# A change to a kernel

A Trainium2 kernel in raw Bass. Each change is traced through the code before it is run; then its result is given, and at the end why.

## The inputs

From the reference program:

~~~python
D_MODEL = 1024
BATCH = 1
SEQ = 128
DEPTH = 2
DEC_BATCH = 1
DEC_SEQ = 512
PAST_LEN = 128
GRID_W = 64
HEAD_DIM = 64
H_NA = 6
H_DN = 4
H_DF = 6
W_NA = H_NA * HEAD_DIM
W_DN = H_DN * HEAD_DIM
W_DF = H_DF * HEAD_DIM
DF_QK = HEAD_DIM // 2
WIN_R = 8
WIN_C = 16
QCB = 16
KCB = 32
CONV_K = 5
CHUNK = 64
Q_BLOCK = 128
D_FF = 2816
N_EXPERTS = 8
TOP_K = 2
MOE_FF = 1408
N_DENSE = (DEPTH + 1) // 2
N_MOE = DEPTH // 2
ALPHA = (2 * DEPTH) ** 0.25
BETA_INIT = (8 * DEPTH) ** -0.25
LN_EPS = 1e-5
RMS_EPS = 1e-6
ROPE_BASE = 10000.0
NEG_INF = -1e30
PROJ_SIZES = (W_NA, W_NA, W_NA, 3 * W_DN, W_DN, 2 * H_DN, 2 * H_DN, W_DF, W_DF, W_DF)
P_IN = 3 * W_NA + 4 * W_DN + 4 * H_DN + 3 * W_DF
kernel_name = 'hybrid_natten_deltanet_diffattn_step'
~~~

The reference program's inputs, by name, type and shape:

~~~text
x_prompt: float32 [1, 128, 1024]
x_sample: float32 [1, 512, 1024]
cache_na_k: float32 [1, 2, 128, 6, 64]
cache_na_v: float32 [1, 2, 128, 6, 64]
cache_df_k: float32 [1, 2, 128, 6, 64]
cache_df_v: float32 [1, 2, 128, 6, 64]
state_dn: float32 [1, 2, 2, 4, 64, 64]
c: float32 [1, 1024]
c_ctx: float32 [1024]
ada_w: float32 [2, 1024, 6144]
ada_b: float32 [2, 6144]
w_in: float32 [2, 1024, 3344]
conv_dn: float32 [2, 5, 768]
a_log_dn: float32 [2, 2, 4]
dt_bias_dn: float32 [2, 2, 4]
onorm_dn: float32 [2, 64]
rpb_na: float32 [2, 6, 15, 31]
lambda_df: float32 [2, 4, 32]
subln_df: float32 [2, 64]
w_out: float32 [2, 1024, 1024]
ln1_g: float32 [2, 1024]
ln1_b: float32 [2, 1024]
ln2_g: float32 [2, 1024]
ln2_b: float32 [2, 1024]
ffn_w_gate: float32 [1, 1024, 2816]
ffn_w_up: float32 [1, 1024, 2816]
ffn_w_down: float32 [1, 2816, 1024]
router_w: float32 [1, 1024, 8]
router_b: float32 [1, 8]
moe_w_gate: float32 [1, 8, 1024, 1408]
moe_w_up: float32 [1, 8, 1024, 1408]
moe_w_down: float32 [1, 8, 1408, 1024]
~~~

## The kernel

This version passes the check below. Parts that the changes do not touch are left out, as marked.

~~~python
import math
from contextlib import ExitStack
import numpy as np
import concourse.bass as bass
from concourse import mybir
ALU = mybir.AluOpType
ACT = mybir.ActivationFunctionType
F32 = mybir.dt.float32
U32 = mybir.dt.uint32
AX = mybir.AxisListType
P = 128
D = 1024
KD = D // P
TILES = 5
TOK = TILES * P
HALF = TOK // 2
DEPTH = 2
HD = 64
H_NA, H_DN, H_DF = 6, 4, 6
W_NA, W_DN, W_DF = H_NA * HD, H_DN * HD, H_DF * HD
DFQ = HD // 2
GRID_W, ROWS = 64, 8
WIN_R, WIN_C = 8, 16
CONV_K = 5
UNIT_FF = 1408
UF = UNIT_FF // P
DENSE_UNITS, EXPERTS = 2, 8
MORE_UNITS = EXPERTS - DENSE_UNITS
ALPHA = (2 * DEPTH) ** 0.25
LN_EPS, RMS_EPS = 1e-5, 1e-6
NEG = -1e30
BANK = 512
ADA_LOADS = 6 * D // P // 2
FEAT_TILES = 18
FEAT_LOADS = FEAT_TILES // 2
TOKM_LOADS = 4
OUT_LOADS = 4
FIRST_FEAT = ADA_LOADS
FIRST_TOKM = FIRST_FEAT + FEAT_LOADS
FIRST_OUT = FIRST_TOKM + TOKM_LOADS
LOADS = FIRST_OUT + OUT_LOADS
RING = 4
RING_W = 2 * KD * P
FIXED_IN_SLOT = [sum((i + 3) % RING == s for i in range(LOADS)) for s in range(RING)]
UNIT_IN_SLOT = [len(range(s, UF, RING)) for s in range(RING)]
C_ID, C_UP, C_LO, C_ONE, C_BLK = (P * i for i in range(5))
C_KEEP = 5 * P
C_LEV = C_KEEP
NLEV = 7
C_ROPE = C_LEV + 2 * NLEV * P
C_BIAS = C_ROPE + P + 2 * 512
SHIFT_W = 63 + P
C_IOTA = C_BIAS + SHIFT_W + GRID_W
C_ALL = C_IOTA + EXPERTS
PR_SUB, PR_ON = 0, HD
PR_ALOG, PR_DTB = 2 * HD, 2 * HD + 8
PR_LAM = PR_DTB + 8
PR_RB = PR_LAM + 4 * DFQ
PR_ADAB = PR_RB + EXPERTS
PR_CONV = PR_ADAB + 6 * KD
PR_SC = PR_CONV + 6 * CONV_K
PR_RW = PR_SC + 4
PR_WAB = PR_RW + KD * EXPERTS
PR_ALL = PR_WAB + KD * 16
VT_W = 1040
NA_J = 14
UNITS_DN = 5
JOBS = TILES * (H_NA + H_DF)
SLOTS = 6
# ... lines 70 to 103 left out
    def __init__(self, eng, sem, per_layer, layer):
        self.eng, self.sem, self.per_layer, self.layer, self.n = eng, sem, per_layer, layer, 0
    def mark(self, ins):
        ins.then_inc(self.sem, 1)
        self.n += 1
        return self.n
    def after(self, n):
        self.eng.wait_ge(self.sem, self.layer * self.per_layer + n)
    def __call__(self, ins):
        self.after(self.mark(ins))
def build(nc, links_per_layer, x_in, cond_in, const_in, par_in, ln_in, ada_in, feat_in, tokm_in, out_in,
# ... lines 115 to 117 left out
    with ExitStack() as ctx:
        arena = ctx.enter_context(nc.sbuf_tensor("arena", [P, 53200], F32))
        psum = ctx.enter_context(nc.psum_tensor("psum", [P, 8 * BANK], F32))
        used = [0]
        def take(n):
            at = used[0]
            used[0] += n
            assert used[0] <= 53200, used[0]
            return arena[:, at:at + n]
        def parts(region, *sizes):
            out, at = [], 0
            for n in sizes:
                out.append(region[:, at:at + n])
                at += n
            assert at <= region.shape[1], (at, region.shape)
            return out
        def bank(b, lo=0, hi=BANK):
            return psum[:, b * BANK + lo:b * BANK + hi]
        def heads(ap, n, w=HD):
            return ap.rearrange("p (h d) -> p h d", h=n)
        keep = take(C_KEEP)
        ident, upper, lower, ones, blocks = (keep[:, i * P:(i + 1) * P] for i in range(5))
        iota8 = take(EXPERTS)
        X = take(TILES * D)
# ... lines 142 to 146 left out
        gate = take(TILES * EXPERTS)
        misc = take(720)
        ring = take(RING * RING_W)
        slot = [ring[:, s * RING_W:(s + 1) * RING_W] for s in range(RING)]
        HTO = take(KD * TOK)
        HT = HTO.rearrange("p (k t) -> p k t", k=KD)
        O = HTO.rearrange("p (t d) -> p t d", t=TILES)
        R1 = take(FEAT_TILES * TOK + TILES * VT_W)
        FT = R1[:, 0:FEAT_TILES * TOK].rearrange("p (i t) -> p i t", i=FEAT_TILES)
        VT = R1[:, FEAT_TILES * TOK:].rearrange("p (t d) -> p t d", t=TILES)
        OT = R1[:, 0:KD * TOK].rearrange("p (k t) -> p k t", k=KD)
        hid_r, acc_r, silu_r = parts(R1, UF * TOK, TILES * D, 2 * TOK)
        HID = hid_r.rearrange("p (f t) -> p f t", f=UF)
        ACC = acc_r.rearrange("p (t d) -> p t d", t=TILES)
        SG = silu_r.rearrange("p (s t) -> p s t", s=2)
        R2 = take(UF * D)
        WD = R2.rearrange("p (f d) -> p f d", f=UF)
        RL = take(4 * D)
# ... lines 165 to 168 left out
        A, AQ, E, AS, XX, XT = (b.rearrange("p (d h j) -> p d h j", d=2, h=4) for b in (bA, bAQ, bE, bS, bX, bXT))
        KV = bKV.rearrange("p (t c) -> p t c", t=TILES)
# ... lines 171 to 180 left out
        (z, zr, za, sp, gg, beta, eg, tl, cd, egb) = parts(misc, *[TILES * 8] * 10)
# ... lines 182 to 185 left out
        unused = misc[:, 712:716]
        def sem(name):
            return ctx.enter_context(nc.semaphore(name))
# ... lines 189 to 194 left out
        s_ring = [sem(f"ring_in{i}") for i in range(RING)]
        s_wd = sem("down_in")
# ... lines 197 to 204 left out
        ring_used = sem("ring_used")
# ... lines 206 to 221 left out
        s_router = sem("router_done")
        s_g = sem("hidden_gate")
        s_u = sem("hidden_up")
        s_down = sem("down_done")
        s_scond = sem("cond_silu")
        a_link = sem("act_link")
        a_ht = sem("act_ht")
# ... lines 229 to 242 left out
        a_gb = sem("act_gate_rows")
        a_sg = sem("act_hidden_silu")
        a_gsil = sem("act_gate_silu")
# ... lines 246 to 249 left out
        v_ht = sem("vec_ht")
# ... lines 251 to 274 left out
        v_hid = sem("vec_hidden")
        v_acc = sem("vec_unit_added")
        v_x2 = sem("vec_x2")
# ... lines 278 to 282 left out
        g_st = sem("pool_state_zero")
        def units_before(l):
            return DENSE_UNITS * l
        def place(l, i):
            return LOADS * l + UF * units_before(l) + i
        def unit_place(l, u, f):
            return LOADS * (l + 1) + UF * (units_before(l) + u) + f
        def fixed_slot(i):
            return (i + 3) % RING
        def fixed_landed(l, i):
            s = fixed_slot(i)
            return s_ring[s], 16 * (FIXED_IN_SLOT[s] * l + UNIT_IN_SLOT[s] * units_before(l) + i // RING + 1)
        def unit_landed(l, u, f):
            s = f % RING
            return s_ring[s], 16 * (FIXED_IN_SLOT[s] * (l + 1) + UNIT_IN_SLOT[s] * (units_before(l) + u) + f // RING + 1)
        CREDIT = 3
        def mixed_before(l, more=0):
            return TILES * l + 1 + more
        def added(U, t=0):
            return TILES * U + t + 1
        def hidden(U, f=0):
            return UF * U + f + 1
        def carry(v):
            v.memset(unused[:, 0:1], 0.0)
# ... lines 307 to 317 left out
        def job_of(it):
            return max(n for n in range(JOBS) if first_item[n] <= it)
        biased_before = [sum(j[1] == "na" and j[0] > 0 for j in jobs[:n]) for n in range(len(jobs) + 1)]
        five_before = [sum(j[0] > 0 for j in jobs[:n]) for n in range(len(jobs) + 1)]
        N_BIASED, N_FIVE = biased_before[-1], five_before[-1]
        PROMPT_JOBS = H_NA + H_DF
        LAST_PROMPT_NA, LAST_PROMPT_DF = H_NA - 1, PROMPT_JOBS - 1
        SEGMENTS = ((0, PROMPT_JOBS), (PROMPT_JOBS, JOBS))
        DN_PE_N = 2 + 2 * (NLEV - 1) + 3
        DN_V = 4 + 2 * (NLEV - 1) + 3
        DN_A = 1 + (NLEV - 2) + 1
        DN_G = 6 + (NLEV - 1)
        block = ctx.enter_context(nc.Block())
        @block.sync
        def _(sp):
# ... lines 333 to 338 left out
            with sp.Fori(0, DEPTH) as l:
                def load(src, i):
                    sp.wait_ge(ring_used, place(l, i) + 1)
                    sp.dma_start(slot[fixed_slot(i)], src).then_inc(s_ring[fixed_slot(i)], 16)
# ... lines 343 to 381 left out
                sp.wait_ge(s_st_out, 128 * (l + 1))
                sp.dma_start(RL[:, 2 * D:4 * D], ln_in[l, 0]).then_inc(s_ln, 16)
                load(out_in[l, OUT_LOADS - 1], LOADS - 1)
                sp.wait_ge(v_x1, TILES * (l + 1))
                sp.dma_start(RL[:, 2 * D:4 * D], ln_in[l, 1]).then_inc(s_ln, 16)
                with sp.Fori(0, DENSE_UNITS + MORE_UNITS * l) as u:
                    for f in range(UF):
                        sp.wait_ge(ring_used, unit_place(l, u, f) + 1)
                        if f == RING:
                            sp.dma_start(R2, down_in[units_before(l) + u]).then_inc(s_wd, 16)
                        sp.dma_start(slot[f % RING], unit_in[units_before(l) + u, f]).then_inc(s_ring[f % RING], 16)
            sp.wait_ge(v_x2, mixed_before(DEPTH))
            sp.dma_start(y_prompt, xt[0]).then_inc(s_y_out, 16)
            for t in range(1, TILES):
# ... lines 396 to 400 left out
        def _(pe):
            pe.wait_ge(s_const, 32)
            pe.wait_ge(s_scond, 1)
            pe.matmul(bank(7, 0, 8), ident, ident[:, 0:8], start=True, stop=True).then_inc(ring_used, CREDIT)
            with pe.Fori(0, DEPTH) as l:
                with pe.Fori(0, ADA_LOADS // RING) as a:
# ... lines 407 to 418 left out
                def turn_input(second):
                    for k in range(KD):
                        if k >= 4:
                            pe.wait_ge(a_ht if k % 2 else v_ht, 16 * l + 8 * second + 2 * (k // 2 - 2) + 2)
                        b = 2 * (k % 4)
                        for t in range(1, TILES):
                            pe.transpose(bank(b, (t - 1) * P, t * P), xt[t][:, k * P:(k + 1) * P], ident)
                        pe.transpose(bank(b + 1, 0, P), xt[0][:, k * P:(k + 1) * P], ident).then_inc(s_tr, 1)
# ... lines 427 to 502 left out
                for n, tiles in enumerate(dn_units):
# ... lines 504 to 549 left out
                    S = states[0 if n == 0 else 1]
# ... lines 551 to 618 left out
                def turn_probs(j):
                    t, kind, h = jobs[j]
                    pr = prob[first_item[j] % SLOTS]
                    pe.wait_ge(v_p, JOBS * l + j + 1)
                    if j >= 1:
                        pe.wait_ge(a_pt, JOBS * l + j)
                    for s in range(1 if t == 0 else TILES):
                        if s == 4:
                            pe.wait_ge(v_o, JOBS * l + j)
                        dst = bank(6, s * P, (s + 1) * P) if s < 4 else bank(7, 0, P)
                        mm = pe.matmul(dst, pr[:, s * P:(s + 1) * P], ident, start=True, stop=True)
                    mm.then_inc(s_pt, 1)
# ... lines 631 to 663 left out
                def gate_rows(second):
                    for c in range(2):
                        for g in range(2):
                            for j in range(4):
                                k = 4 * g + j
                                m = 2 * (KD * (5 if second else 2) + k) + c
                                mm = pe.matmul(bank(4 + 2 * c + g, j * P, (j + 1) * P), mod[:, m:m + 1].broadcast_to([P, P]),
                                               ident, start=True, stop=True)
                            mm.then_inc(s_gb, 1)
                gate_rows(0)
                pe.wait_ge(a_ot, 10 * (l + 1))
                for n in range(20):
# ... lines 676 to 681 left out
                    for k in range(KD):
                        mm = pe.matmul(bank(n % 4, 0, 256), OT[:, k, t * P:(t + 1) * P], w[:, k, :],
                                       start=(k == 0), stop=(k == KD - 1))
                        if k == 0 and t == 0 and c:
                            mm.then_inc(ring_used, 1)
                    mm.then_inc(s_o, 1)
                pe.wait_ge(v_x1, TILES * (l + 1))
                pe.wait_ge(a_gb, 8 * l + 4)
                turn_input(1)
                pe.wait_ge(v_ht, 16 * (l + 1))
                pe.wait_ge(a_ht, 16 * (l + 1))
                for t in range(TILES):
                    for k in range(KD):
# ... lines 695 to 697 left out
                        if k == 0 and t == 0:
                            mm.then_inc(ring_used, 1)
                mm.then_inc(s_router, 1)
                gate_rows(1)
                with pe.Fori(0, DENSE_UNITS + MORE_UNITS * l) as u:
                    U = units_before(l) + u
                    for f in range(UF):
                        b = 4 * (f % 2)
                        pe.wait_ge(*unit_landed(l, u, f))
                        if f == 0:
                            pe.wait_ge(v_rt, l + 1)
                            pe.wait_ge(a_gb, 8 * (l + 1))
                            pe.wait_ge(v_acc, added(U))
                        if f >= 2:
                            pe.wait_ge(v_hid, hidden(U, f - 1))
                        w = slot[f % RING].rearrange("p (i k f) -> p i k f", i=2, k=KD)
                        for i in range(2):
                            for k in range(KD):
                                for g in range(2):
                                    mm = pe.matmul(bank(b + 2 * i + g, 0, HALF), w[:, i, k, :],
                                                   HT[:, k, g * HALF:(g + 1) * HALF], start=(k == 0), stop=(k == KD - 1))
                                    if i == 0 and k == 0 and g == 0 and f:
                                        mm.then_inc(ring_used, 1)
                            mm.then_inc(s_u if i else s_g, 1)
                    pe.wait_ge(s_wd, 16 * (U + 1))
                    for t in range(TILES):
                        b = (4, 6, 0, 2, 4)[t]
                        if t == 0:
                            pe.wait_ge(v_hid, hidden(U, UF))
                        if t == 4:
                            pe.wait_ge(v_acc, added(U, 1))
                        for f in range(UF):
                            for g in range(2):
                                mm = pe.matmul(bank(b + g), HID[:, f, t * P:(t + 1) * P], WD[:, f, g * BANK:(g + 1) * BANK],
                                               start=(f == 0), stop=(f == UF - 1))
                                if t == 0 and f == 0 and g == 0:
                                    mm.then_inc(ring_used, 1)
                        mm.then_inc(s_down, 1)
        @block.scalar
        def _(act):
            act.wait_ge(s_cond, 16)
            act.activation(scond, cond, ACT.Silu).then_inc(s_scond, 1)
            with act.Fori(0, DEPTH) as l:
                link = Links(act, a_link, links_per_layer["act"], l)
                def move_input(second):
                    for k in range(1, KD, 2):
                        act.wait_ge(s_tr, 16 * l + 8 * second + k + 1)
                        at = 2 * (3 * KD * second + k)
                        for c, (lo, hi, src) in enumerate(((0, P, bank(2 * (k % 4) + 1, 0, P)), (P, TOK, bank(2 * (k % 4))))):
                            act.activation(HT[:, k, lo:hi], src, ACT.Identity, bias=mod[:, at + c:at + c + 1],
                                           scale=mod[:, at + 2 * KD + c:at + 2 * KD + c + 1]).then_inc(a_ht, 1)
                act.wait_ge(v_mod, l + 1)
                move_input(0)
# ... lines 751 to 829 left out
                def move_probs(j):
                    w = P if jobs[j][0] == 0 else 4 * P
                    act.wait_ge(s_pt, JOBS * l + j + 1)
                    if j >= 2:
                        act.wait_ge(s_pv, JOBS * l + j - 1)
                    act.copy(probT[j % 2][:, 0:w], bank(6, 0, w)).then_inc(a_pt, 1)
# ... lines 836 to 846 left out
                for n in range(10):
                    t, g = n // 2, n % 2
                    act.wait_ge(s_ot, 10 * l + n + 1)
                    act.copy(OT[:, 4 * g:4 * g + 4, t * P:(t + 1) * P], bank(n % 4).rearrange("p (k j) -> p k j", k=4)).then_inc(a_ot, 1)
                def move_gate_rows(second):
                    for c in range(2):
                        for g in range(2):
                            act.wait_ge(s_gb, 8 * l + 4 * second + 2 * c + g + 1)
                            act.copy(g_row[c][:, g * BANK:(g + 1) * BANK], bank(4 + 2 * c + g)).then_inc(a_gb, 1)
                for d in range(2):
                    act.wait_ge(v_st[d], UNITS_DN * (l + 1))
                move_gate_rows(0)
                def deviations(which):
                    act.wait_ge(v_var, 3 * l + which + 1)
                    link(act.activation(rstd, mv.rearrange("p (t c) -> p t c", t=TILES)[:, :, 1], ACT.Ln, bias=LN_EPS))
                    act.activation(rstd, rstd, ACT.Exp, scale=-0.5).then_inc(a_rstd, 1)
                deviations(1)
                move_input(1)
                move_gate_rows(1)
                act.wait_ge(v_lg, l + 1)
                act.activation(wts[:, 0:5], wts[:, 0:5], ACT.Exp).then_inc(a_rt, 1)
                with act.Fori(0, DENSE_UNITS + MORE_UNITS * l) as u:
                    U = units_before(l) + u
                    for f in range(UF):
                        b = 4 * (f % 2)
                        act.wait_ge(s_g, UF * U + f + 1)
                        act.wait_ge(v_hid, hidden(U, f - 1 if f >= 2 else 0))
                        act.activation(SG[:, f % 2, :].rearrange("p (g t) -> p g t", g=2),
                                       psum[:, b * BANK:(b + 2) * BANK].rearrange("p (g t) -> p g t", g=2)[:, :, 0:HALF],
                                       ACT.Silu).then_inc(a_sg, 1)
                deviations(2)
            found["act"] = link.n
        @block.vector
        def _(v):
            for i, s in enumerate((v_x2, v_acc, v_hid), 1):
                v.memset(unused[:, i:i + 1], 0.0).then_inc(s, 1)
            with v.Fori(0, DEPTH) as l:
                link = Links(v, v_link, links_per_layer["vec"], l)
                v.wait_ge(s_par, 16 * (l + 1))
                v.wait_ge(ring_used, place(l, ADA_LOADS) + CREDIT)
                link(v.tensor_tensor(mod.rearrange("p (f c) -> p f c", c=2), bank(0, 0, 96).rearrange("p (f c) -> p f c", c=2),
                                     par[:, PR_ADAB:PR_ADAB + 48].unsqueeze(2).broadcast_to([P, 48, 2]), ALU.add))
                m2 = mod.rearrange("p (s c f) -> p s c f", s=2, c=3)[:, :, 1, :]
                v.tensor_scalar(m2, m2, 1.0, None, ALU.add).then_inc(v_mod, 1)
                v.wait_ge(v_mod, l + 1)
                def move_input(second):
                    for k in range(0, KD, 2):
                        v.wait_ge(s_tr, 16 * l + 8 * second + k + 1)
                        at = 2 * (3 * KD * second + k)
                        for c, (lo, hi, src) in enumerate(((0, P, bank(2 * (k % 4) + 1, 0, P)), (P, TOK, bank(2 * (k % 4))))):
                            v.tensor_scalar(HT[:, k, lo:hi], src, mod[:, at + 2 * KD + c:at + 2 * KD + c + 1],
                                            mod[:, at + c:at + c + 1], ALU.mult, ALU.add).then_inc(v_ht, 1)
                move_input(0)
                for i in range(0, FEAT_TILES, 2):
# ... lines 901 to 922 left out
                    def tap(k):
                        return par[:, PR_CONV + CONV_K * i + k:PR_CONV + CONV_K * i + k + 1]
# ... lines 925 to 958 left out
                def dirs(ap, d, t):
                    return ap[:, gcol[d][t]:gcol[d][t] + 4]
# ... lines 961 to 966 left out
                for n, tiles in enumerate(dn_units):
                    pb, ab_, gb, vb = (c * (UNITS_DN * l + n) for c in (DN_PE_N, DN_A, DN_G, DN_V))
                    def out4(b, w=P):
                        return bank(b, 0, 4 * w).rearrange("p (h j) -> p h j", h=4)
                    def wide(col, w):
                        return col.unsqueeze(2).broadcast_to([P, 4, w])
# ... lines 973 to 991 left out
                    S = states[0 if n == 0 else 1]
# ... lines 993 to 1087 left out
                def move_last(j):
                    if jobs[j][0] == 0:
                        return
                    v.wait_ge(s_pt, JOBS * l + j + 1)
                    if j >= 2:
                        v.wait_ge(s_pv, JOBS * l + j - 1)
                    v.tensor_copy(probT[j % 2][:, 4 * P:TOK], bank(7, 0, P)).then_inc(v_pt, 1)
                def outputs(j):
                    t, kind, h = jobs[j]
                    at = (0 if kind == "na" else W_NA + W_DN) + h * HD
                    v.wait_ge(s_pv, JOBS * l + j + 1)
                    v.wait_ge(v_p, JOBS * l + j + 1)
                    v.tensor_scalar(O[:, t, at:at + HD], bank(7, 256, 256 + HD), rc[:, j % 4:j % 4 + 1], None, ALU.mult).then_inc(v_o, 1)
# ... lines 1101 to 1136 left out
                def layer_norms(which, done):
# ... lines 1138 to 1146 left out
                    for t in range(TILES):
                        x = xt[t]
                        link(v.tensor_scalar(x, x, mv[:, 2 * t:2 * t + 1], rstd[:, t:t + 1], ALU.subtract, ALU.mult))
                        link(v.tensor_tensor(x, x, ln_g, ALU.mult))
                        v.tensor_tensor(x, x, ln_b, ALU.add).then_inc(done, 1)
                for n in range(20):
                    c, t = n // TILES, n % TILES
                    x = xt[t][:, c * 256:(c + 1) * 256]
                    if n == 0:
                        v.wait_ge(a_gb, 8 * l + 4)
                    v.wait_ge(s_o, 20 * l + n + 1)
                    tmp = tmp_o[:, (n % 2) * 256:(n % 2 + 1) * 256]
# ... lines 1159 to 1164 left out
                move_input(1)
                v.wait_ge(s_router, l + 1)
                link(v.tensor_tensor(lg.rearrange("p (t e) -> p t e", t=TILES), bank(0, 0, 40).rearrange("p (t e) -> p t e", t=TILES),
                                     par[:, PR_RB:PR_RB + EXPERTS].unsqueeze(1).broadcast_to([P, TILES, EXPERTS]), ALU.add))
# ... lines 1169 to 1174 left out
                top3 = top.rearrange("p (t e) -> p t e", t=TILES)
                v.tensor_tensor(wts[:, 0:5].unsqueeze(2), top3[:, :, 1:2], top3[:, :, 0:1], ALU.subtract).then_inc(v_lg, 1)
                link(v.tensor_copy(lg, idx.bitcast(U32)))
                v.wait_ge(a_rt, l + 1)
# ... lines 1179 to 1181 left out
                for t in range(TILES):
# ... lines 1183 to 1186 left out
                    link(v.tensor_tensor(g, g, top[:, e8], ALU.add))
                v.tensor_scalar(gate, gate, par[:, PR_SC + 2:PR_SC + 3], par[:, PR_SC + 3:PR_SC + 4], ALU.mult, ALU.add).then_inc(v_rt, 1)
                with v.Fori(0, DENSE_UNITS + MORE_UNITS * l) as u:
                    U = units_before(l) + u
                    for f in range(UF):
                        b = 4 * (f % 2) + 2
                        v.wait_ge(s_u, UF * U + f + 1)
                        v.wait_ge(a_sg, UF * U + f + 1)
                        v.tensor_tensor(HID[:, f, :].rearrange("p (g t) -> p g t", g=2), SG[:, f % 2, :].rearrange("p (g t) -> p g t", g=2),
                                        psum[:, b * BANK:(b + 2) * BANK].rearrange("p (g t) -> p g t", g=2)[:, :, 0:HALF],
                                        ALU.mult).then_inc(v_hid, 1)
                    v.wait_ge(v_rt, l + 1)
                    v.wait_ge(g_acc, l + 1)
                    v.wait_ge(v_acc, added(U))
                    for t in range(TILES):
                        b = (4, 6, 0, 2, 4)[t]
                        v.wait_ge(s_down, TILES * U + t + 1)
                        v.scalar_tensor_tensor(ACC[:, t, :], psum[:, b * BANK:(b + 2) * BANK], gate[:, bass.ds(u + t * EXPERTS, 1)],
                                               ACC[:, t, :], ALU.mult, ALU.add).then_inc(v_acc, 1)
                v.wait_ge(v_acc, added(units_before(l) + DENSE_UNITS + MORE_UNITS * l))
                v.wait_ge(s_ln, 32 * (l + 1))
                v.wait_ge(a_gb, 8 * (l + 1))
                for t in range(TILES):
                    link(v.tensor_tensor(ACC[:, t, :], ACC[:, t, :], g_row[0 if t == 0 else 1], ALU.mult))
                    link(v.scalar_tensor_tensor(xt[t], xt[t], ALPHA, ACC[:, t, :], ALU.mult, ALU.add))
                layer_norms(2, v_x2)
                v.wait_ge(v_x2, mixed_before(l + 1))
            found["vec"] = link.n
        @block.gpsimd
        def _(pool):
            with pool.Fori(0, DEPTH) as l:
                link = Links(pool, g_link, links_per_layer["pool"], l)
                pool.wait_ge(s_const, 32)
                pool.wait_ge(v_x2, mixed_before(l))
                pool.tensor_tensor(st_p, keep[:, 0:4 * P], keep[:, 0:4 * P], ALU.subtract).then_inc(g_st, 1)
                pool.wait_ge(s_rope, 16 * (l + 1))
                for r in range(6):
                    i = 12 + r
                    pool.wait_ge(a_feat if i % 2 else v_feat, 9 * l + i // 2 + 1)
                    if r >= 2:
                        pool.wait_ge(v_rot, 12 * l + 2 * (r - 1))
                    pool.tensor_tensor(rot[:, (r % 2) * 512:(r % 2 + 1) * 512], FT[:, i, P:TOK], cosT, ALU.mult).then_inc(g_rot, 1)
                pool.wait_ge(a_kv, 5 * (l + 1))
                pool.wait_ge(s_kv_out, 64 * (l + 1))
                pool.wait_ge(v_beta, 2 * (l + 1))
                pool.wait_ge(a_gate, 6 * (l + 1))
                pool.wait_ge(s_lev, 16 * (l + 1))
                id4 = ident.unsqueeze(1).broadcast_to([P, 4, P])
                b3 = beta.rearrange("p (t c) -> p t c", t=TILES)
                for n, tiles in enumerate(dn_units):
                    pb, ab, vb = (c * (UNITS_DN * l + n) for c in (DN_PE_N, DN_A, DN_V))
                    gb = DN_G * (UNITS_DN * l + n)
                    for d in range(2):
                        t = tiles[d]
                        bt = b3[:, t, 4 * d:4 * d + 4]
                        pool.wait_ge(a_dn[d], ab + 1)
                        pool.tensor_tensor(A[:, d], E[:, d], bt.unsqueeze(2).broadcast_to([P, 4, P]), ALU.mult).then_inc(g_dn[d], 1)
                        pool.tensor_tensor(AQ[:, d], E[:, d], (upper, lower)[d].unsqueeze(1).broadcast_to([P, 4, P]), ALU.mult).then_inc(g_dn[d], 1)
                    for d in range(2):
                        t = tiles[d]
                        bt = b3[:, t, 4 * d:4 * d + 4]
                        pool.tensor_tensor(VB[:, d].rearrange("p (h j) -> p h j", h=4), KV[:, t, 256:512].rearrange("p (h j) -> p h j", h=4),
                                           bt.unsqueeze(2).broadcast_to([P, 4, HD]), ALU.mult).then_inc(g_dn[d], 1)
                        pool.tensor_tensor(KTL[:, d].rearrange("p (h j) -> p h j", h=4), KV[:, t, 0:256].rearrange("p (h j) -> p h j", h=4),
                                           tl[:, gcol[d][t]:gcol[d][t] + 4].unsqueeze(2).broadcast_to([P, 4, HD]), ALU.mult).then_inc(g_dn[d], 1)
                    def masked(d, m):
                        return pool.tensor_tensor(AS[:, d], A[:, d], lev[:, d, m].unsqueeze(1).broadcast_to([P, 4, P]), ALU.mult)
                    for d in range(2):
                        pool.wait_ge(v_dn[d], vb + 2)
                        masked(d, 0).then_inc(g_dn[d], 1)
                        pool.wait_ge(g_dn[d], gb + 5)
                        pool.tensor_tensor(XX[:, d], id4, AS[:, d], ALU.subtract).then_inc(g_dn[d], 1)
                    for m in range(1, NLEV):
                        for d in range(2):
                            pool.wait_ge(s_dn[d], pb + (2 if m == 1 else 2 * m - 1))
                            if m == 1:
                                pool.wait_ge(g_dn[d], gb + 6)
                            masked(d, m).then_inc(g_dn[d], 1)
                pool.wait_ge(v_x1, TILES * (l + 1))
                pool.wait_ge(s_o, 20 * (l + 1))
                zero40 = ones.unsqueeze(1).broadcast_to([P, TILES * KD, P])
                pool.tensor_tensor(acc_r.rearrange("p (n j) -> p n j", j=P), zero40, zero40, ALU.subtract).then_inc(g_acc, 1)
            found["pool"] = link.n
    return found
_PROGRAM_INPUTS = ["x", "cond", "const", "par", "ln", "ada", "feat", "tokm", "out", "unit", "down", "ctx_na_k", "ctx_na_v",
                   "ctx_df_k", "ctx_df_v", "state", "rpb"]
_OUTS = [("y_prompt", (P, D)), ("y_sample", (4 * P, D)), ("new_na_k", (DEPTH, P, W_NA)), ("new_na_v", (DEPTH, P, W_NA)),
         ("new_df_k", (DEPTH, P, W_DF)), ("new_df_v", (DEPTH, P, W_DF)), ("new_dn_state", (DEPTH, 2, H_DN, HD, HD))]
def lay_out(x_prompt, x_sample, cache_na_k, cache_na_v, cache_df_k, cache_df_v, state_dn, c, c_ctx, ada_w, ada_b, w_in,
            conv_dn, a_log_dn, dt_bias_dn, onorm_dn, rpb_na, lambda_df, subln_df, w_out, ln1_g, ln1_b, ln2_g, ln2_b,
            ffn_w_gate, ffn_w_up, ffn_w_down, router_w, router_b, moe_w_gate, moe_w_up, moe_w_down):
    L = DEPTH
# ... lines 1279 to 1282 left out
    def rows(v):
        return np.broadcast_to(v[:, None, :], (L, P, v.shape[-1]))
    def tiles_of(w, n):
        w = w.reshape(L, KD, P, n, -1)
        return w.transpose(0, 3, 2, 1, 4).reshape(L, n, P, -1)
# ... lines 1288 to 1303 left out
    def pairs(w):
        t = tiles_of(w, w.shape[-1] // P)
        return t.reshape(L, -1, 2, P, KD * P).transpose(0, 1, 3, 2, 4).reshape(L, -1, P, 2 * KD * P)
# ... lines 1307 to 1310 left out
    def unit_tiles(dense, moe):
        w = np.concatenate([dense[0].reshape(D, DENSE_UNITS, UNIT_FF).transpose(1, 0, 2), moe[0]])
        return w.reshape(-1, KD, P, UF, P).transpose(0, 3, 2, 1, 4).reshape(-1, UF, P, KD * P)
    a["unit"] = np.concatenate([unit_tiles(ffn_w_gate, moe_w_gate), unit_tiles(ffn_w_up, moe_w_up)], -1)
    down = np.concatenate([ffn_w_down[0].reshape(DENSE_UNITS, UNIT_FF, D), moe_w_down[0]])
    a["down"] = down.reshape(-1, UF, P, D).transpose(0, 2, 1, 3).reshape(-1, P, UF * D)
    def feat_major(k):
        return k[0].reshape(L, P, 3, P).transpose(0, 3, 2, 1).reshape(L, P, 3, P)
# ... lines 1319 to 1328 left out
def kernel(**inputs):
# ... lines 1330 to 1332 left out
    def program(links):
        nc = bacc.Bacc("TRN2", target_bir_lowering=False, num_devices=1)
        args = [nc.dram_tensor(f"in_{n}", arrays[n].shape, F32, kind="ExternalInput").ap() for n in _PROGRAM_INPUTS]
        args += [nc.dram_tensor(f"out_{n}", shape, F32, kind="ExternalOutput").ap() for n, shape in _OUTS]
        return nc, build(nc, links, *args)
# ... lines 1338 to 1345 left out
~~~

## The check

Each version is built for the chip and then run in the instruction-level simulator with its race detector on. The run must end, and the outputs must be finite and agree with the reference within bounds. A version can fail by a data race, a semaphore race, a deadlock, NaN or inf, wrong values, a read of memory that it has not written, or a refusal by the build. The simulator fills memory that was never written with NaN and refuses most reads of bytes that still belong to an earlier tile.

## Change 1, to the kernel above

~~~diff
--- before.py
+++ after.py
@@ -7,6 +7,7 @@
 ACT = mybir.ActivationFunctionType
 F32 = mybir.dt.float32
 U32 = mybir.dt.uint32
+F32R = mybir.dt.float32r
 AX = mybir.AxisListType
 P = 128
 D = 1024
@@ -30,6 +31,7 @@
 LN_EPS, RMS_EPS = 1e-5, 1e-6
 NEG = -1e30
 BANK = 512
+KEPT = 11320
 ADA_LOADS = 6 * D // P // 2
 FEAT_TILES = 18
 FEAT_LOADS = FEAT_TILES // 2
@@ -42,7 +44,12 @@
 RING = 4
 RING_W = 2 * KD * P
 FIXED_IN_SLOT = [sum((i + 3) % RING == s for i in range(LOADS)) for s in range(RING)]
-UNIT_IN_SLOT = [len(range(s, UF, RING)) for s in range(RING)]
+DOWN_BLOCKS = [(g, f) for g in range(2) for f in range(UF)]
+DOWN_LOADS = (3, 3, 3, 2, 4, 3, 2, 2)
+HALF_LOADS = len(DOWN_LOADS) // 2
+UNIT_LOADS = UF + len(DOWN_LOADS)
+UNIT_IN_SLOT = [len(range(s, UNIT_LOADS, RING)) for s in range(RING)]
+ADDS = 2 * 5
 C_ID, C_UP, C_LO, C_ONE, C_BLK = (P * i for i in range(5))
 C_KEEP = 5 * P
 C_LEV = C_KEEP
@@ -116,13 +123,19 @@
           y_prompt, y_sample, new_na_k, new_na_v, new_df_k, new_df_v, new_state):
     found = {}
     with ExitStack() as ctx:
-        arena = ctx.enter_context(nc.sbuf_tensor("arena", [P, 53200], F32))
+        arena = ctx.enter_context(nc.sbuf_tensor("arena", [P, KEPT], F32))
+        twins = {}
+        def twin(name, n):
+            with nc.sbuf_tensor(name, [P, n], F32) as plain:
+                pass
+            twins[name] = ctx.enter_context(nc.sbuf_tensor(name + "_rounded", [P, n], F32R))
+            return plain[:, :]
         psum = ctx.enter_context(nc.psum_tensor("psum", [P, 8 * BANK], F32))
         used = [0]
         def take(n):
             at = used[0]
             used[0] += n
-            assert used[0] <= 53200, used[0]
+            assert used[0] <= KEPT, used[0]
             return arena[:, at:at + n]
         def parts(region, *sizes):
             out, at = [], 0
@@ -146,22 +159,29 @@
         mod = take(2 * 6 * KD)
         gate = take(TILES * EXPERTS)
         misc = take(720)
-        ring = take(RING * RING_W)
+        RL = take(4 * D)
+        ring = twin("ring", RING * RING_W)
         slot = [ring[:, s * RING_W:(s + 1) * RING_W] for s in range(RING)]
-        HTO = take(KD * TOK)
+        HTO = twin("input", KD * TOK)
         HT = HTO.rearrange("p (k t) -> p k t", k=KD)
         O = HTO.rearrange("p (t d) -> p t d", t=TILES)
-        R1 = take(FEAT_TILES * TOK + TILES * VT_W)
+        R12 = twin("stage", FEAT_TILES * TOK + TILES * VT_W + 11700)
+        R1 = R12[:, 0:FEAT_TILES * TOK + TILES * VT_W]
         FT = R1[:, 0:FEAT_TILES * TOK].rearrange("p (i t) -> p i t", i=FEAT_TILES)
         VT = R1[:, FEAT_TILES * TOK:].rearrange("p (t d) -> p t d", t=TILES)
         OT = R1[:, 0:KD * TOK].rearrange("p (k t) -> p k t", k=KD)
-        hid_r, acc_r, silu_r = parts(R1, UF * TOK, TILES * D, 2 * TOK)
-        HID = hid_r.rearrange("p (f t) -> p f t", f=UF)
+        R2 = R12[:, FEAT_TILES * TOK + TILES * VT_W:]
+        hid_hi, hid_lo, hi_r, acc_r, hth_r = parts(R12, UF * TOK, UF * TOK, 2 * RING_W, TILES * D, KD * TOK)
+        HID_HI, HID_LO = (r.rearrange("p (f t) -> p f t", f=UF) for r in (hid_hi, hid_lo))
         ACC = acc_r.rearrange("p (t d) -> p t d", t=TILES)
-        SG = silu_r.rearrange("p (s t) -> p s t", s=2)
-        R2 = take(UF * D)
-        WD = R2.rearrange("p (f d) -> p f d", f=UF)
-        RL = take(4 * D)
+        HT_HI = hth_r.rearrange("p (k t) -> p k t", k=KD)
+        def hi_at(p, n):
+            at = RING_W + RING_W // 2 if p == UNIT_LOADS - 1 else p % 2 * RING_W
+            return hi_r[:, at:at + n]
+        def words(p):
+            return RING_W if p < UF else DOWN_LOADS[p - UF] * BANK
+        def r32(ap):
+            return bass.AP(twins[ap.tensor.name], ap.offset, ap.ap)
         g_row = [RL[:, 0:D], RL[:, D:2 * D]]
         ln_g, ln_b = RL[:, 2 * D:3 * D], RL[:, 3 * D:4 * D]
         lev, bA, bAQ, bE, bS, bX, bXT, bKV = parts(R2, 2 * NLEV * P, *[2 * 4 * P] * 6, TILES * 2 * W_DN)
@@ -193,7 +213,6 @@
         s_par = sem("par_in")
         s_ln = sem("ln_in")
         s_ring = [sem(f"ring_in{i}") for i in range(RING)]
-        s_wd = sem("down_in")
         s_lev = sem("level_masks_in")
         s_rope = sem("rope_in")
         s_bias_in = sem("bias_tables_in")
@@ -242,6 +261,9 @@
         a_ot = sem("act_outputs_moved")
         a_gb = sem("act_gate_rows")
         a_sg = sem("act_hidden_silu")
+        a_hh = sem("act_hidden_high")
+        a_hi = sem("act_weights_high")
+        a_hth = sem("act_input_high")
         a_gsil = sem("act_gate_silu")
         a_rt = sem("act_router")
         a_lam = sem("act_lambda")
@@ -274,19 +296,23 @@
         v_lam = sem("vec_lambda_sums")
         v_hid = sem("vec_hidden")
         v_acc = sem("vec_unit_added")
+        v_hl = sem("vec_hidden_low")
+        v_lo = sem("vec_weights_low")
+        v_htl = sem("vec_input_low")
         v_x2 = sem("vec_x2")
         g_link = sem("pool_link")
         g_rot = sem("pool_rot")
         g_dn = [sem(f"pool_dn{d}") for d in range(2)]
         g_init = sem("pool_init")
         g_acc = sem("pool_acc_zero")
+        g_lo = sem("pool_weights_low")
         g_st = sem("pool_state_zero")
         def units_before(l):
             return DENSE_UNITS * l
         def place(l, i):
-            return LOADS * l + UF * units_before(l) + i
+            return LOADS * l + UNIT_LOADS * units_before(l) + i
         def unit_place(l, u, f):
-            return LOADS * (l + 1) + UF * (units_before(l) + u) + f
+            return LOADS * (l + 1) + UNIT_LOADS * (units_before(l) + u) + f
         def fixed_slot(i):
             return (i + 3) % RING
         def fixed_landed(l, i):
@@ -295,11 +321,12 @@
         def unit_landed(l, u, f):
             s = f % RING
             return s_ring[s], 16 * (FIXED_IN_SLOT[s] * (l + 1) + UNIT_IN_SLOT[s] * (units_before(l) + u) + f // RING + 1)
+        ADDED = ADDS // 2
         CREDIT = 3
         def mixed_before(l, more=0):
             return TILES * l + 1 + more
         def added(U, t=0):
-            return TILES * U + t + 1
+            return ADDS * U + t + ADDED
         def hidden(U, f=0):
             return UF * U + f + 1
         def carry(v):
@@ -385,11 +412,14 @@
                 sp.wait_ge(v_x1, TILES * (l + 1))
                 sp.dma_start(RL[:, 2 * D:4 * D], ln_in[l, 1]).then_inc(s_ln, 16)
                 with sp.Fori(0, DENSE_UNITS + MORE_UNITS * l) as u:
-                    for f in range(UF):
-                        sp.wait_ge(ring_used, unit_place(l, u, f) + 1)
-                        if f == RING:
-                            sp.dma_start(R2, down_in[units_before(l) + u]).then_inc(s_wd, 16)
-                        sp.dma_start(slot[f % RING], unit_in[units_before(l) + u, f]).then_inc(s_ring[f % RING], 16)
+                    for p in range(UNIT_LOADS):
+                        sp.wait_ge(ring_used, unit_place(l, u, p) + 1)
+                        if p < UF:
+                            src = unit_in[units_before(l) + u, p]
+                        else:
+                            at = sum(DOWN_LOADS[:p - UF]) * BANK
+                            src = down_in[units_before(l) + u, :, at:at + words(p)]
+                        sp.dma_start(slot[p % RING][:, 0:words(p)], src).then_inc(s_ring[p % RING], 16)
             sp.wait_ge(v_x2, mixed_before(DEPTH))
             sp.dma_start(y_prompt, xt[0]).then_inc(s_y_out, 16)
             for t in range(1, TILES):
@@ -695,44 +725,62 @@
                         mm = pe.matmul(bank(0, t * EXPERTS, (t + 1) * EXPERTS), HT[:, k, t * P:(t + 1) * P],
                                        par[:, PR_RW + EXPERTS * k:PR_RW + EXPERTS * (k + 1)],
                                        start=(k == 0), stop=(k == KD - 1))
-                        if k == 0 and t == 0:
-                            mm.then_inc(ring_used, 1)
                 mm.then_inc(s_router, 1)
                 gate_rows(1)
                 with pe.Fori(0, DENSE_UNITS + MORE_UNITS * l) as u:
                     U = units_before(l) + u
                     for f in range(UF):
-                        b = 4 * (f % 2)
-                        pe.wait_ge(*unit_landed(l, u, f))
+                        b = 0 if f % 2 else 4
                         if f == 0:
+                            pe.wait_ge(g_lo, U + 1)
+                            pe.wait_ge(v_htl, KD * (l + 1))
+                            pe.wait_ge(a_gb, 8 * (l + 1))
+                            pe.wait_ge(v_acc, added(U) - 4)
+                        else:
+                            pe.wait_ge(v_lo, (UNIT_LOADS - 1) * U + f)
+                        if f == 1:
                             pe.wait_ge(v_rt, l + 1)
-                            pe.wait_ge(a_gb, 8 * (l + 1))
                             pe.wait_ge(v_acc, added(U))
                         if f >= 2:
                             pe.wait_ge(v_hid, hidden(U, f - 1))
-                        w = slot[f % RING].rearrange("p (i k f) -> p i k f", i=2, k=KD)
+                        hi, lo = (r32(w).rearrange("p (i k f) -> p i k f", i=2, k=KD) for w in (hi_at(f, RING_W), slot[f % RING]))
                         for i in range(2):
                             for k in range(KD):
-                                for g in range(2):
-                                    mm = pe.matmul(bank(b + 2 * i + g, 0, HALF), w[:, i, k, :],
-                                                   HT[:, k, g * HALF:(g + 1) * HALF], start=(k == 0), stop=(k == KD - 1))
-                                    if i == 0 and k == 0 and g == 0 and f:
+                                for n, (w, x) in enumerate(((hi, HT_HI), (hi, HT), (lo, HT_HI))):
+                                    for g in range(2):
+                                        mm = pe.matmul(bank(b + 2 * i + g, 0, HALF), w[:, i, k, :],
+                                                       r32(x[:, k, g * HALF:(g + 1) * HALF]),
+                                                       start=(k == 0 and n == 0), stop=(k == KD - 1 and n == 2))
+                                        if i == 0 and k == 0 and n == 0 and g == 0:
+                                            mm.then_inc(ring_used, 1)
+                            mm.then_inc(s_u if i else s_g, 1)
+                    for c, n_blocks in enumerate(DOWN_LOADS):
+                        p = UF + c
+                        at = sum(DOWN_LOADS[:c])
+                        pe.wait_ge(v_lo, (UNIT_LOADS - 1) * U + p)
+                        hi, lo = (r32(w).rearrange("p (n d) -> p n d", d=BANK)
+                                  for w in (hi_at(p, words(p)), slot[p % RING][:, 0:words(p)]))
+                        for j in range(n_blocks):
+                            g, f = DOWN_BLOCKS[at + j]
+                            if g == 0:
+                                pe.wait_ge(v_hl, UF * U + f + 1)
+                                if f == 0:
+                                    pe.wait_ge(v_hid, hidden(U, UF - 1))
+                            for n, t in enumerate((0, 1, 2, 3, 4) if g == 0 else (4, 0, 1, 2, 3)):
+                                if f == 0 and g == 0 and t == 4:
+                                    pe.wait_ge(v_hid, hidden(U, UF))
+                                if f == 0 and g == 1 and n:
+                                    pe.wait_ge(v_acc, added(U, n))
+                                b = t if t < 4 else (4, 7)[g]
+                                cols = slice(t * P, (t + 1) * P)
+                                for m, (x, w) in enumerate(((HID_HI, hi), (HID_HI, lo), (HID_LO, hi))):
+                                    mm = pe.matmul(bank(b), r32(x[:, f, cols]), w[:, j, :],
+                                                   start=(f == 0 and m == 0), stop=(f == UF - 1 and m == 2))
+                                    if j == 0 and n == 0 and m == 0:
                                         mm.then_inc(ring_used, 1)
-                            mm.then_inc(s_u if i else s_g, 1)
-                    pe.wait_ge(s_wd, 16 * (U + 1))
-                    for t in range(TILES):
-                        b = (4, 6, 0, 2, 4)[t]
-                        if t == 0:
-                            pe.wait_ge(v_hid, hidden(U, UF))
-                        if t == 4:
-                            pe.wait_ge(v_acc, added(U, 1))
-                        for f in range(UF):
-                            for g in range(2):
-                                mm = pe.matmul(bank(b + g), HID[:, f, t * P:(t + 1) * P], WD[:, f, g * BANK:(g + 1) * BANK],
-                                               start=(f == 0), stop=(f == UF - 1))
-                                if t == 0 and f == 0 and g == 0:
-                                    mm.then_inc(ring_used, 1)
-                        mm.then_inc(s_down, 1)
+                                if f == UF - 1:
+                                    mm.then_inc(s_down, 1)
+                pe.matmul(bank(6, 0, 8), ident, ident[:, 0:8], start=True, stop=True).then_inc(ring_used, 1)
         @block.scalar
         def _(act):
             act.wait_ge(s_cond, 16)
@@ -862,24 +910,43 @@
                     act.activation(rstd, rstd, ACT.Exp, scale=-0.5).then_inc(a_rstd, 1)
                 deviations(1)
                 move_input(1)
+                for k in range(KD):
+                    if k % 2 == 0:
+                        act.wait_ge(v_ht, 16 * l + 8 + k + 2)
+                    else:
+                        act.wait_ge(a_ht, 16 * l + 8 + k + 1)
+                    act.copy(r32(HT_HI[:, k, :]), HT[:, k, :]).then_inc(a_hth, 1)
                 move_gate_rows(1)
                 act.wait_ge(v_lg, l + 1)
                 act.activation(wts[:, 0:5], wts[:, 0:5], ACT.Exp).then_inc(a_rt, 1)
                 with act.Fori(0, DENSE_UNITS + MORE_UNITS * l) as u:
                     U = units_before(l) + u
+                    def weights_high(p):
+                        act.wait_ge(*unit_landed(l, u, p))
+                        act.wait_ge(ring_used, unit_place(l, u, p) - 1 + CREDIT)
+                        act.copy(r32(hi_at(p, words(p))), slot[p % RING][:, 0:words(p)]).then_inc(a_hi, 1)
+                    def hidden_high(f):
+                        act.wait_ge(v_hid, hidden(U, f + 1))
+                        act.copy(r32(HID_HI[:, f, :]), HID_LO[:, f, :]).then_inc(a_hh, 1)
+                    weights_high(0)
                     for f in range(UF):
-                        b = 4 * (f % 2)
+                        b = 0 if f % 2 else 4
+                        weights_high(f + 1)
                         act.wait_ge(s_g, UF * U + f + 1)
-                        act.wait_ge(v_hid, hidden(U, f - 1 if f >= 2 else 0))
-                        act.activation(SG[:, f % 2, :].rearrange("p (g t) -> p g t", g=2),
+                        act.activation(HID_LO[:, f, :].rearrange("p (g t) -> p g t", g=2),
                                        psum[:, b * BANK:(b + 2) * BANK].rearrange("p (g t) -> p g t", g=2)[:, :, 0:HALF],
                                        ACT.Silu).then_inc(a_sg, 1)
+                        if f:
+                            hidden_high(f - 1)
+                    hidden_high(UF - 1)
+                    for p in range(UF + 1, UNIT_LOADS):
+                        weights_high(p)
                 deviations(2)
             found["act"] = link.n
         @block.vector
         def _(v):
-            for i, s in enumerate((v_x2, v_acc, v_hid), 1):
-                v.memset(unused[:, i:i + 1], 0.0).then_inc(s, 1)
+            for i, (s, n) in enumerate(((v_x2, 1), (v_acc, ADDED), (v_hid, 1)), 1):
+                v.memset(unused[:, i:i + 1], 0.0).then_inc(s, n)
             with v.Fori(0, DEPTH) as l:
                 link = Links(v, v_link, links_per_layer["vec"], l)
                 v.wait_ge(s_par, 16 * (l + 1))
@@ -1164,6 +1231,10 @@
                 v.wait_ge(v_x1, TILES * (l + 1))
                 move_input(1)
                 v.wait_ge(s_router, l + 1)
+                for k in range(KD):
+                    v.wait_ge(a_hth, 8 * l + k + 1)
+                    v.tensor_tensor(r32(HT[:, k, :]), HT[:, k, :], HT_HI[:, k, :], ALU.subtract).then_inc(v_htl, 1)
+                v.wait_ge(s_router, l + 1)
                 link(v.tensor_tensor(lg.rearrange("p (t e) -> p t e", t=TILES), bank(0, 0, 40).rearrange("p (t e) -> p t e", t=TILES),
                                      par[:, PR_RB:PR_RB + EXPERTS].unsqueeze(1).broadcast_to([P, TILES, EXPERTS]), ALU.add))
                 for t in range(TILES):
@@ -1188,21 +1259,41 @@
                 v.tensor_scalar(gate, gate, par[:, PR_SC + 2:PR_SC + 3], par[:, PR_SC + 3:PR_SC + 4], ALU.mult, ALU.add).then_inc(v_rt, 1)
                 with v.Fori(0, DENSE_UNITS + MORE_UNITS * l) as u:
                     U = units_before(l) + u
+                    def weights_low(p):
+                        v.wait_ge(a_hi, UNIT_LOADS * U + p + 1)
+                        w = slot[p % RING][:, 0:words(p)]
+                        v.tensor_tensor(r32(w), w, hi_at(p, words(p)), ALU.subtract).then_inc(v_lo, 1)
+                    def hidden_low(f):
+                        v.wait_ge(a_hh, UF * U + f + 1)
+                        h = HID_LO[:, f, :]
+                        v.tensor_tensor(r32(h), h, HID_HI[:, f, :], ALU.subtract).then_inc(v_hl, 1)
+                    def add(g):
+                        for n, t in enumerate((0, 1, 2, 3, 4) if g == 0 else (4, 0, 1, 2, 3)):
+                            b = t if t < 4 else (4, 7)[g]
+                            acc = ACC[:, t, g * BANK:(g + 1) * BANK]
+                            v.wait_ge(s_down, ADDS * U + TILES * g + n + 1)
+                            v.scalar_tensor_tensor(acc, bank(b), gate[:, bass.ds(u + t * EXPERTS, 1)], acc,
+                                                   ALU.mult, ALU.add).then_inc(v_acc, 1)
                     for f in range(UF):
-                        b = 4 * (f % 2) + 2
+                        b = (0 if f % 2 else 4) + 2
+                        weights_low(f + 1)
                         v.wait_ge(s_u, UF * U + f + 1)
                         v.wait_ge(a_sg, UF * U + f + 1)
-                        v.tensor_tensor(HID[:, f, :].rearrange("p (g t) -> p g t", g=2), SG[:, f % 2, :].rearrange("p (g t) -> p g t", g=2),
-                                        psum[:, b * BANK:(b + 2) * BANK].rearrange("p (g t) -> p g t", g=2)[:, :, 0:HALF],
+                        h = HID_LO[:, f, :].rearrange("p (g t) -> p g t", g=2)
+                        v.tensor_tensor(h, h, psum[:, b * BANK:(b + 2) * BANK].rearrange("p (g t) -> p g t", g=2)[:, :, 0:HALF],
                                         ALU.mult).then_inc(v_hid, 1)
+                        if f:
+                            hidden_low(f - 1)
+                    hidden_low(UF - 1)
                     v.wait_ge(v_rt, l + 1)
                     v.wait_ge(g_acc, l + 1)
                     v.wait_ge(v_acc, added(U))
-                    for t in range(TILES):
-                        b = (4, 6, 0, 2, 4)[t]
-                        v.wait_ge(s_down, TILES * U + t + 1)
-                        v.scalar_tensor_tensor(ACC[:, t, :], psum[:, b * BANK:(b + 2) * BANK], gate[:, bass.ds(u + t * EXPERTS, 1)],
-                                               ACC[:, t, :], ALU.mult, ALU.add).then_inc(v_acc, 1)
+                    for p in range(UF + 1, UF + HALF_LOADS + 1):
+                        weights_low(p)
+                    add(0)
+                    for p in range(UF + HALF_LOADS + 1, UNIT_LOADS):
+                        weights_low(p)
+                    add(1)
                 v.wait_ge(v_acc, added(units_before(l) + DENSE_UNITS + MORE_UNITS * l))
                 v.wait_ge(s_ln, 32 * (l + 1))
                 v.wait_ge(a_gb, 8 * (l + 1))
@@ -1266,6 +1357,10 @@
                 pool.wait_ge(s_o, 20 * (l + 1))
                 zero40 = ones.unsqueeze(1).broadcast_to([P, TILES * KD, P])
                 pool.tensor_tensor(acc_r.rearrange("p (n j) -> p n j", j=P), zero40, zero40, ALU.subtract).then_inc(g_acc, 1)
+                with pool.Fori(0, DENSE_UNITS + MORE_UNITS * l) as u:
+                    U = units_before(l) + u
+                    pool.wait_ge(a_hi, UNIT_LOADS * U + 1)
+                    pool.tensor_tensor(r32(slot[0]), slot[0], hi_at(0, RING_W), ALU.subtract).then_inc(g_lo, 1)
             found["pool"] = link.n
     return found
 _PROGRAM_INPUTS = ["x", "cond", "const", "par", "ln", "ada", "feat", "tokm", "out", "unit", "down", "ctx_na_k", "ctx_na_v",
@@ -1313,7 +1408,7 @@
         return w.reshape(-1, KD, P, UF, P).transpose(0, 3, 2, 1, 4).reshape(-1, UF, P, KD * P)
     a["unit"] = np.concatenate([unit_tiles(ffn_w_gate, moe_w_gate), unit_tiles(ffn_w_up, moe_w_up)], -1)
     down = np.concatenate([ffn_w_down[0].reshape(DENSE_UNITS, UNIT_FF, D), moe_w_down[0]])
-    a["down"] = down.reshape(-1, UF, P, D).transpose(0, 2, 1, 3).reshape(-1, P, UF * D)
+    a["down"] = down.reshape(-1, UF, P, 2, BANK).transpose(0, 2, 3, 1, 4).reshape(-1, P, UF * D)
     def feat_major(k):
         return k[0].reshape(L, P, 3, P).transpose(0, 3, 2, 1).reshape(L, P, 3, P)
     a["ctx_na_k"], a["ctx_df_k"] = feat_major(cache_na_k), feat_major(cache_df_k)
~~~

### Trace

1. Hunks in order.
- Constants: `KEPT`, `DOWN_LOADS` (8 loads, 22 blocks), `UNIT_LOADS` = 19, `ADDS` = 10.
- Memory: the arena shrinks. `twin` makes F32 and F32R views for ring, input and stage. `R12` holds HID_HI, HID_LO, `hi_r`, ACC and HT_HI.
- Semaphores: `s_wd` goes; a_hh, a_hi, a_hth, v_hl, v_lo, v_htl and g_lo arrive. `place`, `unit_place` and `added` are renumbered.
- SP: down weights come through the ring.
- PE: three-product matmuls, new bank order, moved `ring_used` increments, a trailing matmul on bank 6.
- ACT: high parts of input, weights and hidden. DVE: low parts, and ten half-row adds. Pool: low part of slot 0 for load p=0.
- Host: down is laid out as (g, f, 512).

2. Space, in words: 11320 + 8192 + 5120 + 28420 = 53052, below the earlier 53200. Stage has 16720 + 11700 = 28420. Its unit views take 7040 + 7040 + 4096 + 5120 + 5120 = 28416, which fits the `parts` assertion. The delta-net views in R2 need 1792 + 6144 + 2560 = 10496 of 11700. Visible kept pieces: 640 + 8 + 5120 + 40 + 720 + 96 + 4096 = 10720, plus `par` of 554 if it is held there, 11274. The rest of that sum is in left-out lines.

3. Do the twins alias? The plain tensor's scope closes just before an equally large F32R tensor is taken, so stack allocation gives the same address. `r32` keeps offset and pattern, and both dtypes have 4 bytes. Each matmul operand passed through `r32` has a producer that writes through `r32`: HT_HI (ACT), HT (DVE), hi weights (ACT), slots (DVE, Pool for load p=0), HID_HI (ACT), HID_LO (DVE `hidden_low`). No raw DMA bytes reach a rounded matmul.

4. Ring accounting. Increment m means load m-1 is finished, since matmuls complete in order, as the Trainium skill says for TensorE. SP issues load n at `ring_used` n+1, that is n-2 increments, so load n-3 is finished. The unit's last load, p=18, is in slot 2; next unit p=0 uses slot 0, last held by p=16, distance 3. p=1 follows 17 and p=2 follows 18, both distance 3; p=3 follows 15. The next layer starts at slot 3, distance 4. The slots hold.

5. Is an increment lost when the router's goes? Old: router plus 10 plus 1 per unit. New: p=0 of the first unit reports the last out load, 19 starts per unit report predecessors, and the matmul after the loop reports the final p=18. The sum is 41 + 19 per unit, matching `place`. Landed counts: `UNIT_IN_SLOT` = (5,5,5,4); p=18 is slot 2, ordinal 4+1 = 5. They agree.

6. High-weight buffers. `weights_high(p)` waits `unit_place - 1 + 3`, n-1 increments, so load n-2 is finished. p=2 over p=0 is safe. p=15 has 4 blocks, 2048 words at 2048..4096. p=17 takes 2048..3072 and p=18 takes 3072..4096; for p=18, load 16 is finished, hence 15 too. Next p=0 overwrites 0..2048, last used by p=16, with 17 finished. Next p=1 needs 18 finished and waits for it. DVE's read is covered too: PE waited `v_lo` before consuming.

7. Can the start deadlock? p=2 lands only after PE starts p=0. PE at f=0 needs `g_lo` U+1, `v_htl`, a_gb and v_acc. Pool needs a_hi 19U+1, from `weights_high(0)`, whose ring wait is met at the start of the last out load. ACT has run `move_gate_rows(1)` by then. DVE computes v_htl before the router work. Then `weights_high(1)` waits for PE starting p=0. No cycle.

8. Middle trip, f=5: ACT makes hi(6) once PE has started 5, silu(5), hidden_high(4). DVE does low(6), product 5, hidden_low(4) after a_hh 11U+5. PE at f=6 waits v_lo 18U+6 and v_hid 11U+6, meaning f=4 has left banks 4..7. Removal of the old SG wait matters little: HID_LO has its own column block per f, and reuse in the next unit follows s_g behind all earlier PE reads.

9. Down phase. f=9 used banks 0..3 and f=10 used 4..7. g=0 opens banks 0..3 after v_hid 11U+11, then bank 4 after 11U+12. g=1 starts t=4 in bank 7, already drained by that count. For n=1..4 it uses bank n-1 after v_acc 10U+5+n, the add for t=n-1. Accumulation groups open together sit in separate banks, so no `start` clears another's bits. Loads 3+3+3+2 = 11 put g=1 exactly at c=4, p=15.

10. Does DVE block PE there? DVE runs low(12..15), add(0), low(16..18), add(1). hi(15) requires p=13 finished; PE reaches p=14 with low(14), so low(15) is available, and add(0)'s s_down values come from p=14. p=15 first runs t=4 without v_acc, raising the increment for hi(16). add(0) releases the others. s_down is 10 per unit, matching `ADDS * U + TILES * g + n + 1`.

11. Next unit: f=0 uses banks 4..7 with v_acc ≥ 10U+1, one g=1 add done, which is bank 7; bank 4 was drained in add(0). f=1 uses banks 0..3 with v_acc ≥ 10U+5, all done. Initial v_acc is 5 from the memset, so U=0 meets both. Router bank 0 is protected by v_rt at f=1. The trailing matmul on bank 6 follows v_hid of f=10, bank 6's last reader.

12. Input split. HT even k: `v_ht` 16l+8+k+2; odd: `a_ht` 16l+8+k+1; both equal the increments through k. DVE overwrites HT with its low part only after s_router, so the router reads complete input. Same-engine read-after-write is semaphore-ordered: hidden_low via a_hh, ACC via `added(U)`. The Trainium skill warns that DVE's drain alone would not suffice, and no new pair leans on it.

13. ACC and HT_HI now lie in former R2. Pool zeroes ACC after v_x1 and s_o, and ACT writes HT_HI after the second input transpose, behind v_x1. `hi_r` covers part of VT and part of lev, long consumed. In layer 1, the reload of `lev` (words 16720..18512) overlaps ACC from 18176, read by DVE until the layer's end. That load's wait is left out. Likewise the ada matmuls' wait for bank 0 is left out; a wait through `added` would adapt with its new definition. Neither can be called a fault from print.

14. Host layout: transpose gives (unit, P, g, f, 512), matching `DOWN_BLOCKS` with g outer and `w[:, j, :]`. Hi·hi, hi·lo and lo·hi omit only lo·lo, so error is small. PSUM products stay at 320 and 512 columns, in one bank. No GpSimd operand is in PSUM.

15. No fault follows from the visible lines. The riskiest new access is the hi buffer at p=17/18 and next p=1, closed by the `ring_used` wait for `unit_place - 1 + CREDIT`. The remaining risk is the unseen reload of the level masks over ACC, which would be a data race. The forecast is a pass.

Verdict before the run: it passes the check (chance of passing: 77 in 100).

### Result

The version read memory that it had not written, or went out of bounds.

~~~text
RuntimeError: Attempt to read data for sbuf tensor stage (id: 11) accessed memory that's potentially conflicting with
  - stage_rounded (line 131, 
~~~

## Trying a fix

The message refuses a read named `stage`, the plain tensor, where the bytes conflict with `stage_rounded`, allocated over it at line 131, the `twins[name]` line; the text is cut after that. Ring and input bytes were read plain earlier without refusal, so the overlap alone is not the fault. ACT writes `r32(HT_HI[:, k, :])`, giving those bytes to `stage_rounded`; DVE then waits `a_hth` and reads `HT_HI[:, k, :]` plain. That is the likely first refusal, set off by the `v_htl` subtraction. The same slip stands in `weights_low` and Pool's subtraction, which read `hi_at` plain, and in `hidden_low`, which reads `HID_HI` plain. Each such read must use the tensor that wrote the bytes. Writing plain instead would give the rounded matmuls unrounded producers, so the four reads change.

~~~diff
--- before.py
+++ after.py
@@ -1234,5 +1234,5 @@
                 for k in range(KD):
                     v.wait_ge(a_hth, 8 * l + k + 1)
-                    v.tensor_tensor(r32(HT[:, k, :]), HT[:, k, :], HT_HI[:, k, :], ALU.subtract).then_inc(v_htl, 1)
+                    v.tensor_tensor(r32(HT[:, k, :]), HT[:, k, :], r32(HT_HI[:, k, :]), ALU.subtract).then_inc(v_htl, 1)
                 v.wait_ge(s_router, l + 1)
                 link(v.tensor_tensor(lg.rearrange("p (t e) -> p t e", t=TILES), bank(0, 0, 40).rearrange("p (t e) -> p t e", t=TILES),
@@ -1263,9 +1263,9 @@
                         v.wait_ge(a_hi, UNIT_LOADS * U + p + 1)
                         w = slot[p % RING][:, 0:words(p)]
-                        v.tensor_tensor(r32(w), w, hi_at(p, words(p)), ALU.subtract).then_inc(v_lo, 1)
+                        v.tensor_tensor(r32(w), w, r32(hi_at(p, words(p))), ALU.subtract).then_inc(v_lo, 1)
                     def hidden_low(f):
                         v.wait_ge(a_hh, UF * U + f + 1)
                         h = HID_LO[:, f, :]
-                        v.tensor_tensor(r32(h), h, HID_HI[:, f, :], ALU.subtract).then_inc(v_hl, 1)
+                        v.tensor_tensor(r32(h), h, r32(HID_HI[:, f, :]), ALU.subtract).then_inc(v_hl, 1)
                     def add(g):
                         for n, t in enumerate((0, 1, 2, 3, 4) if g == 0 else (4, 0, 1, 2, 3)):
@@ -1361,5 +1361,5 @@
                     U = units_before(l) + u
                     pool.wait_ge(a_hi, UNIT_LOADS * U + 1)
-                    pool.tensor_tensor(r32(slot[0]), slot[0], hi_at(0, RING_W), ALU.subtract).then_inc(g_lo, 1)
+                    pool.tensor_tensor(r32(slot[0]), slot[0], r32(hi_at(0, RING_W)), ALU.subtract).then_inc(g_lo, 1)
             found["pool"] = link.n
     return found
~~~

All printed reads of high parts now name the tensor that wrote them; low parts were already read rounded by PE, and plain inputs of the subtractions were written plain. Addresses, counts and space stay the same. New risk: an elementwise instruction now mixes a float32 and a float32r input, which the build may refuse. A hidden fault may follow, chiefly the unseen reload of `lev` over `ACC` in the second layer. A pass remains more likely than not. Chance of passing: 72 in 100.

The patched version passed the check.

The run bears out that plain reads of the high parts were the fault the check refused, and shows that the build accepts the float32r operands. The message names one refused read, and the four changes were run only together, so the run does not show each of them to be needed. The patch quiets the check: addresses, waits and arithmetic stay as before, so no overlap or part of the change is given up. The forecast guessed at the left-out reload of `lev`; the check reported no race there.

## Why change 1 failed

The rule is the check's own refusal of bytes that belong to another tile, here applied to two tensor names. Before the change `arena` was writer and reader of every region. The waits put the HT_HI subtract first: DVE issues it before `v_lg`, on which every `weights_high` depends. If the twins share an address, as the scheme requires, the chip would read the same bytes, so only the checker objects. Neither version was run on a chip.

The trace in hindsight. Step 3 asked too little. It asked whether the twins share an address, then tested only operands that themselves go through `r32`: "Each matmul operand passed through `r32` has a producer that writes through `r32`". That sentence holds, but the reverse direction, a plain read after a rounded write, was never tested. Equal addresses were assumed to be enough.

Step 12 treated the `v_htl` subtraction, whose plain read of `HT_HI` is at fault, and checked only its semaphores and the router's read. Steps 6 and 8 likewise passed over `hi_at(p, words(p))` and `HID_HI[:, f, :]` as plain inputs. Step 15 then concluded falsely that no fault follows from the visible lines: the rounded writes and the plain reads are all printed.

The check's printed words on bytes of an earlier tile pointed at the mismatch of names.

The ring, bank and word counts of steps 2, 4 to 6 and 8 to 11 recount correctly.

To carry over. Where a change lays two tensors over the same SBUF bytes, whatever their dtypes, list for every read, on every engine, the tensor name of the last write to those bytes; equal addresses and a correct semaphore do not satisfy this checker.
